# A change to a kernel

A Trainium2 kernel in Tile for eight cores. Each change is traced through the code before it is run; then its result is given, and at the end why.

## The inputs

From the reference program:

~~~python
D_MODEL = 1024
BATCH = 1
SEQ = 1024
DEPTH = 1
N_META = 16
HEAD_DIM = 64
CONV_WIDTH = D_MODEL // 4
CONV_HEADS = CONV_WIDTH // HEAD_DIM
CONV_K = 3
POOL_WIDTH = D_MODEL // 4
POOL_WINDOWS = (2, 4, 8, 16)
N_POOL_GROUPS = len(POOL_WINDOWS)
PG = POOL_WIDTH // N_POOL_GROUPS
ATTN_WIDTH = D_MODEL // 2
ATTN_HEADS = ATTN_WIDTH // HEAD_DIM
MIX_WIDTH = CONV_WIDTH + POOL_WIDTH + ATTN_WIDTH
IN_WIDTH = 3 * CONV_WIDTH + POOL_WIDTH + 3 * ATTN_WIDTH
D_FF = 4 * D_MODEL
Q_BLOCK = 128
EPS = 1e-6
SPLITS = (CONV_WIDTH, 2 * CONV_WIDTH, 3 * CONV_WIDTH,
          3 * CONV_WIDTH + POOL_WIDTH,
          3 * CONV_WIDTH + POOL_WIDTH + ATTN_WIDTH,
          3 * CONV_WIDTH + POOL_WIDTH + 2 * ATTN_WIDTH)
kernel_name = "hybrid_conv_pool_stickbreak_trunk"
_drawn_inputs = setup_float32
def setup_float32(seed: int = 0) -> dict:
    key = jax.random.key(0)
    ks = jax.random.split(key, 12)
    f32 = jnp.float32
    nrm = lambda k, s: jax.random.normal(k, s, f32)
    return {
        "x": nrm(ks[0], (BATCH, SEQ, D_MODEL)),
        "meta_tokens": nrm(ks[1], (N_META, D_MODEL)),
        "g_mix": 1.0 + 0.02 * nrm(ks[2], (DEPTH, D_MODEL)),
        "w_in": nrm(ks[3], (DEPTH, D_MODEL, IN_WIDTH)) * D_MODEL ** -0.5,
        "w_conv": nrm(ks[4], (DEPTH, CONV_K, CONV_WIDTH)) * CONV_K ** -0.5,
        "w_pool": nrm(ks[5], (DEPTH, N_POOL_GROUPS, PG, PG)) * PG ** -0.5,
        "pool_scale": 1.0 + 0.02 * nrm(ks[6], (DEPTH, POOL_WIDTH)),
        "w_out": nrm(ks[7], (DEPTH, MIX_WIDTH, D_MODEL)) * MIX_WIDTH ** -0.5,
        "g_mlp": 1.0 + 0.02 * nrm(ks[8], (DEPTH, D_MODEL)),
        "w_up": nrm(ks[9], (DEPTH, D_MODEL, D_FF)) * D_MODEL ** -0.5,
        "w_down": nrm(ks[10], (DEPTH, D_FF, D_MODEL)) * D_FF ** -0.5,
        "g_final": 1.0 + 0.02 * nrm(ks[11], (D_MODEL,)),
    }
def setup_float32(seed=0):
    import zlib
    import numpy as np
    out = dict(_drawn_inputs(seed))
    spreads = {}
    factors = {'meta_tokens': 2.744,
     'g_mix': 2.988,
     'pool_scale': 31.506,
     'g_mlp': 13.403,
     'g_final': 7.973}
    for name, (base, spread) in spreads.items():
        noise = np.random.default_rng([zlib.crc32(name.encode()), seed]).standard_normal(out[name].shape)
        drawn = base * np.exp(spread * noise) if base else spread * noise
        out[name] = __import__('jax').numpy.asarray(drawn.astype(out[name].dtype))
    for name, factor in factors.items():
        out[name] = (out[name] * factor).astype(out[name].dtype)
    return out
def setup_inputs():
    return {k: jnp.asarray(v).astype(jnp.bfloat16) for k, v in setup_float32(0).items()}
~~~

## The kernel

This version passes the check below.

~~~python
from contextlib import ExitStack
import numpy as np
import concourse.bass as bass
from concourse import mybir
from concourse.libnrt import PhysicalAddress, logical_to_physical_core_id
from concourse.masks import make_identity
from concourse.replica_groups import get_dma_mask_from_physical
F32 = mybir.dt.float32
BF = mybir.dt.bfloat16
AF = mybir.ActivationFunctionType
ALU = mybir.AluOpType
ET = mybir.EngineType
EPS = 1e-6
GROUP = [list(range(8))]
def input_shard_spec():
    return {
        "w_up": (None, None, "hbm"),
        "w_down": (None, None, "hbm"),
        "w_out": (None, None, "hbm"),
        "g_mlp": (None, "hbm"),
        "pool_scale": (None, "hbm"),
        "w_conv": (None, None, "hbm"),
        "w_pool": (None, "hbm", None, None),
        "g_final": ("hbm",),
    }
def target(arm, rank):
    logical = arm.logical - arm.logical % 8 + rank
    phys = logical_to_physical_core_id(logical, arm.node_id_4)
    mask = get_dma_mask_from_physical(arm.pa.phys, phys)
    return PhysicalAddress.from_phys(phys, node_id=arm.node_id_4), mask
def pieces_of(m):
    n = -(-(16 + 128 * m) // 512)
    base, extra = divmod(m, n)
    sizes = [base + (1 if j >= n - extra else 0) for j in range(n)]
    cuts, at = [], 0
    for s in sizes:
        cuts.append((at, at + s))
        at += s
    return cuts
def kernel(tc, ins, outs):
    nc = tc.nc
    x, meta, w_in = ins["x"], ins["meta_tokens"], ins["w_in"]
    w_up, w_down, w_out = ins["w_up"], ins["w_down"], ins["w_out"]
    out = outs[0]
    V, S, G, T, Y = nc.vector, nc.scalar, nc.gpsimd, nc.tensor, nc.sync
    pid = Y.partition_id()
    par = Y.snap(pid % 2)
    opar = Y.snap(1 - par)
    pair = Y.snap(pid // 2)
    pid_t = T.partition_id()
    win = T.snap((pid_t // 2) * 1024)
    coef = np.zeros((2, 128, 5), np.float32)
    for p in range(2):
        for half in range(2):
            w = (2, 4, 8, 16)[2 * p + half]
            for c, j in enumerate((0, 1, 2, 4, 8)):
                coef[p, 64 * half : 64 * half + 64, c] = (1.0 / w if j < w else 0.0) - (j == 0)
    coef_d = nc.inline_tensor(coef.reshape(256, 5))
    es = ExitStack()
    sb = es.enter_context(tc.sbuf_pool(name="sb", bufs=1))
    ring2 = es.enter_context(tc.sbuf_pool(name="ring2", bufs=2))
    ring3 = es.enter_context(tc.sbuf_pool(name="ring3", bufs=3))
    xpool = es.enter_context(tc.sbuf_pool(name="xp", bufs=5))
    xT = sb.tile([128, 9, 8, 128], BF, name="xT")
    yr = [sb.tile([128, 8, 64], BF, name=f"yr{t}") for t in range(2)]
    ycp_o = sb.tile([128, 2, 2, 128], BF, name="ycp_o")
    hT_o = [sb.tile([128, 4, 128], BF, name=f"hT_o{t}") for t in range(2)]
    hs_o = sb.tile([128, 2], F32, name="hs_o")
    mT_o = [[sb.tile([128, 8, 128], BF, name=f"mT_o{t}{i}") for i in range(2)] for t in range(2)]
    og = [sb.tile([128, 8, 257], mybir.dt.int32, name=f"og{t}") for t in range(2)]
    with es, tc.collective(
        replica_groups=GROUP,
        shared_outs=[
            xT[:, 5:9], yr[0][:], yr[1][:], ycp_o[:], hT_o[0][:], hT_o[1][:], hs_o[:],
            *[m[:] for mt in mT_o for m in mt], og[0][:], og[1][:],
        ],
        sems=13,
    ) as cc, tc.manual_schedule():
        S_X, S_A2A, S_YCP, S_H, S_HS, S_M, S_G = 0, 1, 3, 4, 6, 7, 11
        def pair_send(dst, src, sem):
            for arm in tc.SwitchCoreId([ET.Pool]):
                pa, mask = target(arm, (arm.logical % 8) ^ 1)
                cc.remote_dma(
                    dst, src, remote_sem=cc.sems[sem], pid=pa.pnc, routing_id=pa.rid, dma_engine_mask=mask
                )
                cc.wait_inc(cc.sems[sem], bin(mask).count("1"), acquire=[dst])
        recent = []
        def load(dst, src, paced=True):
            i = Y.dma_start(out=dst, in_=src)
            if paced and len(recent) >= 3:
                tc.add_manual_dep(
                    i.ins, recent[-3].ins.name,
                    mybir.DependencyInfo(mybir.DependencyClass.Sync, mybir.DependencyReason.DATA),
                    reason="pace",
                )
            recent.append(i)
            return i
        warm = sb.tile([1, 1], F32, name="warm")
        V.memset(warm[:], 0.0)
        xts = []
        def load_x(i):
            t_ = xpool.tile([128, 1024], BF, name="xt")
            load(t_[:], x[0, 128 * i : 128 * i + 128, :], False)
            xts.append(t_)
        load_x(0)
        S.activation(warm[:], warm[:], AF.Sigmoid)
        prow = sb.tile([20, 128], BF, name="prow")
        wblk = sb.tile([128, 128], BF, name="wblk")
        V.memset(wblk[:], 0.0)
        gf = sb.tile([128, 512], BF, name="gf")
        xm = sb.tile([16, 1024], BF, name="xm")
        for dst, src in (
            (prow[0:8, :], ins["g_mix"][0].rearrange("(a b) -> a b", b=128)),
            (prow[8:12, :], ins["g_mlp"][0].rearrange("(a b) -> a b", b=128)),
            (prow[12:13, :], ins["pool_scale"][:, :]),
            (prow[13:16, :], ins["w_conv"][0]),
            (xm[:], meta[:, :]),
        ):
            S.dma_start(out=dst, in_=src)
        ident = sb.tile([128, 128], BF, name="ident")
        make_identity(nc, ident[:])
        xo = sb.tile([128, 2, 512], BF, name="xo")
        xq = x[0].rearrange("(t q p) d -> q p t d", t=2, p=128)
        own = xpool.tile([128, 1024], BF, name="xt")
        load(own[:], xq[bass.ds(pair, 1), :, 1, :].rearrange("o p d -> (o p) d"), False)
        load(
            xo[:, 1, :], xq[bass.ds(pair, 1), :, 1, bass.ds(par * 512, 512)].rearrange("o p d -> (o p) d"), False
        )
        load(prow[16:20, :], ins["g_mix"][0].rearrange("(a b) -> a b", b=128)[bass.ds(par * 4, 4), :], False)
        load_x(1)
        w_ina = w_in[0].rearrange("(a p) n -> p a n", p=128)
        wqkv = sb.tile([128, 8, 192], BF, name="wqkv")
        for c in (1, 0, 2):
            load(wqkv[:, :, 64 * c : 64 * c + 64], w_ina[:, :, bass.ds(pid * 64 + (1024 + 512 * c), 64)], False)
        load_x(2)
        load_x(3)
        wcp = [ring2.tile([128, 4, 512], BF, name="wcp") for _ in range(2)]
        for c in (2, 1, 0, 3):
            for h in range(2):
                load(
                    wcp[h][:, :, 128 * c : 128 * c + 128],
                    w_ina[:, 4 * h : 4 * h + 4, bass.ds(par * 128 + 256 * c, 128)],
                )
        cf = sb.tile([128, 5], F32, name="cf")
        load(cf[:], coef_d[:][bass.ds(par * 128, 128), :])
        for g in range(2):
            load(
                wblk[64 * g : 64 * g + 64, 64 * g : 64 * g + 64], ins["w_pool"][0, g],
            )
        load(xo[:, 0, :], xq[bass.ds(pair, 1), :, 0, bass.ds(par * 512, 512)].rearrange("o p d -> (o p) d"))
        wo = sb.tile([128, 8, 512], BF, name="wo")
        wor = w_out[0]
        for k, row in enumerate((par * 128, par * 128 + 256, opar * 128, opar * 128 + 256)):
            load(wo[:, k, :], wor[bass.ds(row, 128), :])
        for h in range(2):
            load(
                wo[:, 4 + 2 * h : 6 + 2 * h, :],
                wor[512 + 256 * h : 768 + 256 * h, :].rearrange("(a p) n -> p a n", p=128),
            )
        load(gf[:], ins["g_final"][0:512].partition_broadcast(128))
        wu = [sb.tile([128, 8, 512], BF, name=f"wu{i}") for i in range(4)]
        w_upa = w_up[0].rearrange("(a p) n -> p a n", p=128)
        for i in range(4):
            for half, p_ in ((0, par), (1, opar)):
                for q in range(2):
                    load(
                        wu[i][:, 4 * half + 2 * q : 4 * half + 2 * q + 2, :],
                        w_upa[:, bass.ds(p_ * 4 + 2 * q, 2), 512 * i : 512 * i + 512],
                    )
        w_dna = w_down[0].rearrange("(a p) n -> p a n", p=128)
        wd = []
        def load_wd(i, tile_):
            p_ = par if i < 4 else opar
            for q in range(2):
                load(
                    tile_[:, 1024 * q : 1024 * q + 1024].rearrange("p (a n) -> p a n", a=2),
                    w_dna[:, bass.ds(p_ * 16 + (4 * (i % 4) + 2 * q), 2), :],
                )
            wd.append(tile_)
        for i in range(4):
            load_wd(i, sb.tile([128, 2048], BF, name=f"wd{i}"))
        mask = sb.tile([128, 128], BF, name="mask")
        G.memset(mask[:], 0.0)
        G.affine_select(
            out=mask[:], in_=mask[:], pattern=[[-1, 128]], compare_op=ALU.is_gt, fill=-30000.0, base=0,
            channel_multiplier=1,
        )
        mhalf = sb.tile([128, 8], F32, name="mhalf")
        G.memset(mhalf[:], -0.5)
        VV = sb.tile([128, 9, 64], BF, name="VV")
        G.memset(VV[:, 0, :], 0.0)
        NB = 3
        aa = [sb.tile([128, 9 * 128], BF, name=f"aa{i}") for i in range(NB)]
        for a_ in aa:
            G.memset(a_[:, 16:128], 0.0)
        mm = es.enter_context(tc.psum_pool(name="mm", bufs=3))
        pt = es.enter_context(tc.psum_pool(name="pt", bufs=2))
        pz = es.enter_context(tc.psum_pool(name="pz", bufs=2))
        pv = es.enter_context(tc.psum_pool(name="pv", bufs=1))
        ss = sb.tile([128, 6], F32, name="ss")
        rs = sb.tile([128, 6], F32, name="rs")
        srcs = [xm, *xts, own]
        def stat(i):
            n = 16 if i == 0 else 128
            junk = ring2.tile([128, 1024], BF, name="xn")
            S.activation(junk[0:n, :], srcs[i][0:n, :], AF.Square, accum_out=ss[0:n, i : i + 1])
        def rstd(i):
            n = 16 if i == 0 else 128
            G.tensor_scalar(rs[0:n, i : i + 1], ss[0:n, i : i + 1], 1.0 / 1024, EPS, ALU.mult, ALU.add)
            G.tensor_tensor(rs[0:n, i : i + 1], rs[0:n, i : i + 1], mhalf[0:n, 0:1], ALU.pow)
        xgs = sb.tile([128, 4, 128], BF, name="xgs")
        pc = sb.tile([128, 20], F32, name="pc")
        def params():
            pc_p = pt.tile([128, 20], BF, name="tp")
            T.transpose(pc_p[:], prow[:], ident[0:20, 0:20])
            V.tensor_copy(pc[:], pc_p[:])
        def own_tile():
            rstd(5)
            xn = ring2.tile([128, 1024], BF, name="xn")
            V.tensor_scalar(xn[:, 0:512], xo[:, 1, :], rs[:, 5:6], None, ALU.mult)
            tp = pt.tile([128, 8, 128], BF, name="tp")
            for k in range(4):
                T.transpose(tp[:, k, :], xn[:, 128 * k : 128 * k + 128], ident[:])
            for k in range(4):
                V.tensor_scalar(xgs[:, k, :], tp[:, k, :], pc[:, 16 + k : 17 + k], None, ALU.mult)
            inc = cc.remote_dma_broadcast_einops(
                xT[:, 5:9].rearrange("p j (h k) t -> p (j h) (k t)", h=2), xgs[:].rearrange("p k t -> p (k t)"),
                remote_sem=cc.sems[S_X], repeat="R p f -> S p R f",
            )
            cc.wait_inc(cc.sems[S_X], inc, acquire=[xT[:, 5:9]])
        def norm_tile(i):
            n = 16 if i == 0 else 128
            rstd(i)
            xn = ring2.tile([128, 1024], BF, name="xn")
            V.tensor_scalar(xn[0:n, :], srcs[i][0:n, :], rs[0:n, i : i + 1], None, ALU.mult)
            tp = pt.tile([128, 8, 128], BF, name="tp")
            for k in range(8):
                T.transpose(tp[:, k, 0:n], xn[0:n, 128 * k : 128 * k + 128], ident[0:n, 0:n])
            for k in range(8):
                V.tensor_scalar(xT[:, i, k, 128 - n : 128], tp[:, k, 0:n], pc[:, k : k + 1], None, ALU.mult)
        QT = sb.tile([64, 1024], BF, name="QT")
        KT = sb.tile([64, 1040], BF, name="KT")
        def project(t0, nt):
            if t0 == 0:
                kp = mm.tile([128, 512], F32, name="mm")
                for k in range(8):
                    T.matmul(
                        kp[0:64, 0:16], lhsT=wqkv[:, k, 64:128], rhs=xT[:, 0, k, 112:128],
                        start=(k == 0), stop=(k == 7),
                    )
                S.copy(KT[:, 0:16], kp[0:64, 0:16])
            n = 128 * nt
            qk = mm.tile([128, 512], F32, name="mm")
            for k in range(8):
                T.matmul(
                    qk[:, 0:n].rearrange("p (t n) -> p t n", t=nt), lhsT=wqkv[:, k, 0:128],
                    rhs=xT[:, 1 + t0 : 1 + t0 + nt, k, :], start=(k == 0), stop=(k == 7),
                )
            S.copy(QT[:, 128 * t0 : 128 * t0 + n], qk[0:64, 0:n])
            V.tensor_copy(KT[:, 16 + 128 * t0 : 16 + 128 * t0 + n], qk[64:128, 0:n])
            vp = mm.tile([128, 512], F32, name="mm")
            if t0 == 0:
                for k in range(8):
                    T.matmul(
                        vp[0:16, 256:320], lhsT=xT[:, 0, k, 112:128], rhs=wqkv[:, k, 128:192],
                        start=(k == 0), stop=(k == 7),
                    )
            for t in range(nt):
                for k in range(8):
                    T.matmul(
                        vp[:, 64 * t : 64 * t + 64], lhsT=xT[:, 1 + t0 + t, k, :], rhs=wqkv[:, k, 128:192],
                        start=(k == 0), stop=(k == 7),
                    )
            if t0 == 0:
                S.copy(VV[0:16, 0, :], vp[0:16, 256:320])
            S.copy(VV[:, 1 + t0 : 1 + t0 + nt, :].rearrange("p a b -> p (a b)"), vp[:, 0 : 64 * nt])
        ysrc = [sb.tile([128, 8, 64], BF, name=f"ysrc{t}") for t in range(2)]
        blocks = {}
        pieces = []
        for i in range(8):
            for b0, b1 in reversed(pieces_of(i + 1)):
                pieces.append((i, b0, b1))
        def stage_a(s):
            i, b0, b1 = pieces[s]
            diag = b1 == i + 1
            k0 = 0 if b0 == 0 else 16 + 128 * b0
            k1 = 16 + 128 * b1
            n = k1 - k0
            if diag:
                P_ = ring2.tile([128, 1041], F32, name="P")
                blocks[i] = P_
                V.memset(P_[:, k1 : k1 + 1], 1.0)
            P_ = blocks[i]
            a_ = aa[i % NB]
            z = pz.tile([128, 512], F32, name="z")
            if diag:
                T.matmul(
                    z[:, n - 128 : n], lhsT=ident[:], rhs=mask[:], start=True, stop=False, skip_group_check=True
                )
            T.matmul(
                z[:, 0:n], lhsT=QT[:, 128 * i : 128 * i + 128], rhs=KT[:, k0:k1], start=not diag, stop=True,
                skip_group_check=True,
            )
            p_ = ring2.tile([128, 512], F32, name="p")
            S.activation(p_[:, 0:n], z[:, 0:n], AF.Sigmoid, scale=-0.125)
            V.tensor_tensor_scan(
                P_[:, k0:k1][:, ::-1], p_[:, 0:n][:, ::-1], p_[:, 0:n][:, ::-1],
                1.0 if diag else P_[:, k1 : k1 + 1], ALU.mult, ALU.bypass,
            )
            if b0 == 0:
                G.tensor_tensor(a_[:, 0:16], P_[:, 1:17], P_[:, 0:16], ALU.subtract)
            kk = 16 + 128 * b0
            G.tensor_tensor(
                a_[:, 128 + 128 * b0 : 128 + 128 * b1], P_[:, kk + 1 : k1 + 1], P_[:, kk:k1], ALU.subtract
            )
        aTs = {}
        yvs = {}
        def stage_b(s):
            i, b0, b1 = pieces[s]
            lo = 0 if b0 == 0 else b0 + 1
            nb = b1 + 1 - lo
            tp = pt.tile([128, 8, 128], BF, name="tp")
            for b in range(nb):
                T.transpose(tp[:, b, :], aa[i % NB][:, 128 * (lo + b) : 128 * (lo + b) + 128], ident[:])
            aT = ring3.tile([128, 5, 128], BF, name="aT")
            S.copy(aT[:, 0:nb, :], tp[:, 0:nb, :])
            aTs[s] = aT
        def stage_c(s):
            i, b0, b1 = pieces[s]
            lo = 0 if b0 == 0 else b0 + 1
            nb = b1 + 1 - lo
            diag = b1 == i + 1
            if diag:
                yvs[i] = pv.tile([128, 64], F32, name="av")
            for b in reversed(range(nb)):
                T.matmul(
                    yvs[i][:], lhsT=aTs[s][:, b, :], rhs=VV[:, lo + b, :], start=(diag and b == nb - 1),
                    stop=(lo + b == 0),
                )
            if lo == 0:
                s0 = 2 * (i % 4)
                V.tensor_copy(
                    ysrc[i // 4][:, s0 : s0 + 2, :], yvs[i][:].unsqueeze(1).broadcast_to([128, 2, 64])
                )
        def send_y(t):
            inc = cc.remote_dma_broadcast_einops(
                yr[t][:], ysrc[t][:], remote_sem=cc.sems[S_A2A + t], rearrange="R p S f -> S p R f"
            )
            cc.wait_inc(cc.sems[S_A2A + t], inc, acquire=[yr[t][:]])
        dg = sb.tile([128, 3, 128], BF, name="dg")
        pw = sb.tile([128, 5, 128], BF, name="pw")
        ycp = sb.tile([128, 2, 2, 128], BF, name="ycp")
        cx = sb.tile([128, 2, 144], F32, name="cx")
        cs = sb.tile([128, 2, 144], BF, name="cs")
        cb = sb.tile([128, 2, 128], F32, name="cb")
        pin = sb.tile([128, 2, 144], BF, name="pin")
        xf = xT[:].rearrange("p j k t -> p (j k t)")
        def conv_weights():
            for j in range(3):
                G.tensor_scalar(dg[:, j, :], ident[:], pc[:, 13 + j : 14 + j], 1.0, ALU.mult, ALU.mult)
            for j in range(5):
                G.tensor_scalar(pw[:, j, :], wblk[:], cf[:, j : j + 1], 1.0, ALU.mult, ALU.mult)
        def cproj(c):
            ps_ = mm.tile([128, 512], F32, name="mm")
            for k in range(8):
                w_ = wcp[k // 4][:, k % 4, 128 * c : 128 * c + 128]
                for t in range(2):
                    T.matmul(
                        ps_[:, 144 * t + 16 : 144 * t + 144], lhsT=w_,
                        rhs=xf[:, bass.ds(win + (1024 * (1 + 4 * t) + 128 * k), 128)],
                        start=(k == 0 and t == 0), stop=(k == 7), skip_group_check=True,
                    )
                    T.matmul(
                        ps_[:, 144 * t : 144 * t + 16], lhsT=w_,
                        rhs=xf[:, bass.ds(win + (1024 * 4 * t + 128 * k + 112), 16)],
                        start=False, stop=(k == 7), skip_group_check=True,
                    )
            return ps_[:, 0:288].rearrange("p (t n) -> p t n", t=2)
        def conv_a():
            S.copy(cx[:], cproj(2))
        def conv_b():
            V.tensor_mul(cs[:], cproj(1), cx[:])
        def conv_c():
            S.copy(cb[:], cproj(0)[:, :, 16:144])
        def conv_d():
            S.copy(pin[:], cproj(3))
        psum2 = [sb.tile([128, 2, 144], BF, name=f"psum{w}") for w in (2, 4, 8)]
        def window_sums():
            for i, w in enumerate((1, 2, 4)):
                src = pin if i == 0 else psum2[i - 1]
                G.tensor_tensor(
                    psum2[i][:, :, 2 * w - 1 : 144], src[:, :, 2 * w - 1 : 144], src[:, :, w - 1 : 144 - w], ALU.add
                )
        def conv_e():
            cvp = mm.tile([128, 512], F32, name="mm")
            cv = cvp[:, 0:256].rearrange("p (t n) -> p t n", t=2)
            for j in range(3):
                T.matmul(cv, lhsT=dg[:, j, :], rhs=cs[:, :, 14 + j : 14 + j + 128], start=(j == 0), stop=(j == 2))
            V.tensor_mul(ycp[:, 0, :, :], cv, cb[:])
        def conv_f():
            plp = mm.tile([128, 512], F32, name="mm")
            pl = plp[:, 0:256].rearrange("p (t n) -> p t n", t=2)
            for c, (src, lag) in enumerate(((pin, 0), (pin, 1), (psum2[0], 2), (psum2[1], 4), (psum2[2], 8))):
                T.matmul(pl, lhsT=pw[:, c, :], rhs=src[:, :, 16 - lag : 144 - lag], start=(c == 0), stop=(c == 4))
            V.tensor_scalar(ycp[:, 1, :, :], pl, pc[:, 12:13], None, ALU.mult)
        h32 = sb.tile([128, 2, 512], F32, name="h32")
        hs = sb.tile([128, 2], F32, name="hs")
        hTm = [sb.tile([128, 4, 128], BF, name=f"hTm{t}") for t in range(2)]
        def hx(t):
            hp = mm.tile([128, 512], F32, name="mm")
            for k in range(4):
                src = ycp if k < 2 else ycp_o
                T.matmul(
                    hp[:], lhsT=src[:, k % 2, t, :], rhs=wo[:, k, :], start=(k == 0), stop=(k == 3)
                )
            V.tensor_add(h32[:, t, :], hp[:], xo[:, t, :])
        yTs = {}
        def y_transpose(t):
            tp = pt.tile([128, 8, 128], BF, name="tp")
            for c in range(4):
                T.transpose(tp[:, c, :], yr[t][:, 2 * c : 2 * c + 2, :].rearrange("p a b -> p (a b)"), ident[:])
            yT = ring2.tile([128, 512], BF, name="hb")
            V.tensor_copy(yT[:], tp[:, 0:4, :].rearrange("p a b -> p (a b)"))
            yTs[t] = yT
        hbs = {}
        def h_attn(t):
            hp = mm.tile([128, 512], F32, name="mm")
            for c in range(4):
                T.matmul(
                    hp[:], lhsT=yTs[t][:, 128 * c : 128 * c + 128], rhs=wo[:, 4 + c, :],
                    start=(c == 0), stop=(c == 3),
                )
            hb = ring2.tile([128, 512], BF, name="hb")
            V.tensor_add(hb[:], hp[:], h32[:, t, :])
            V.tensor_add(h32[:, t, :], hp[:], h32[:, t, :])
            hbs[t] = hb
        def h_transpose(t):
            tp = pt.tile([128, 8, 128], BF, name="tp")
            for k in range(4):
                T.transpose(tp[:, k, :], hbs[t][:, 128 * k : 128 * k + 128], ident[:])
            for k in range(4):
                V.tensor_scalar(hTm[t][:, k, :], tp[:, k, :], pc[:, 8 + k : 9 + k], None, ALU.mult)
            pair_send(hT_o[t][:], hTm[t][:], S_H + t)
            junk = ring2.tile([128, 512], BF, name="hb")
            S.activation(junk[:], h32[:, t, :], AF.Square, accum_out=hs[:, t : t + 1])
        mT = [[sb.tile([128, 8, 128], BF, name=f"mT{t}{i}") for i in range(2)] for t in range(2)]
        def mlp_up(t, g):
            ups = [mm.tile([128, 512], F32, name="mm") for _ in range(2)]
            for half in range(2):
                for j in range(2):
                    for kk in range(4 * half, 4 * half + 4):
                        src = hTm[t] if half == 0 else hT_o[t]
                        for f in range(4):
                            T.matmul(
                                ups[j][:, 128 * f : 128 * f + 128],
                                lhsT=wu[2 * g + j][:, kk, 128 * f : 128 * f + 128], rhs=src[:, kk % 4, :],
                                start=(kk == 0 and f == 0), stop=(kk == 7), skip_group_check=True,
                            )
            for j in range(2):
                rl = ring2.tile([128, 512], F32, name="p")
                S.activation(rl[:], ups[j][:], AF.Relu)
                V.tensor_mul(
                    mT[t][g][:, 4 * j : 4 * j + 4, :].rearrange("p a b -> p (a b)"), rl[:], rl[:]
                )
            pair_send(mT_o[t][g][:], mT[t][g][:], S_M + 2 * t + g)
        r2 = sb.tile([128, 2], F32, name="r2")
        def mlp_down(t):
            dp = mm.tile([128, 512], F32, name="mm")
            for k in range(32):
                src = mT[t][k // 8] if k < 16 else mT_o[t][(k - 16) // 8]
                T.matmul(
                    dp[:], lhsT=src[:, k % 8, :], rhs=wd[k // 4][:, 512 * (k % 4) : 512 * (k % 4) + 512],
                    start=(k == 0), stop=(k == 31),
                )
            h2 = ring2.tile([128, 512], F32, name="p")
            V.scalar_tensor_tensor(h2[:], dp[:], r2[:, t : t + 1], h32[:, t, :], ALU.mult, ALU.add)
            og_s = ring2.tile([128, 257], mybir.dt.int32, name="og_s")
            junk = ring2.tile([128, 512], BF, name="hb")
            S.activation(junk[:], h2[:], AF.Square, accum_out=og_s[:, 256:257].bitcast(F32))
            V.tensor_mul(og_s[:, 0:256].bitcast(BF), h2[:], gf[:])
            inc = cc.remote_dma_broadcast_einops(
                og[t][:], og_s[:], remote_sem=cc.sems[S_G + t], repeat="R p f -> S p R f"
            )
            cc.wait_inc(cc.sems[S_G + t], inc, acquire=[og[t][:]])
        def finish(t):
            st = sb.tile([128, 4], F32, name=f"st{t}")
            stv = og[t][:, :, 256:257].rearrange("p (a b) f -> p a b f", b=2).bitcast(F32)
            V.tensor_add(st[:].unsqueeze(2), stv[:, :, 0, :], stv[:, :, 1, :])
            V.tensor_scalar(st[:], st[:], 1.0 / 1024, EPS, ALU.mult, ALU.add)
            G.tensor_tensor(st[:], st[:], mhalf[:, 0:4], ALU.pow)
            for q in range(4):
                fin = xpool.tile([128, 1024], BF, name="xt")
                for hf in range(2):
                    src = og[t][:, 2 * q + hf, 0:256].bitcast(BF)
                    if hf == 0:
                        V.tensor_scalar(fin[:, 512 * hf : 512 * hf + 512], src, st[:, q : q + 1], None, ALU.mult)
                    else:
                        S.activation(fin[:, 512 * hf : 512 * hf + 512], src, AF.Copy, scale=st[:, q : q + 1])
                Y.dma_start(out=out[0, 512 * t + 128 * q : 512 * t + 128 * q + 128, :], in_=fin[:])
        for i in (1, 5, 0, 2, 3, 4):
            stat(i)
        params()
        norm_tile(1)
        own_tile()
        norm_tile(0)
        norm_tile(2)
        project(0, 2)
        conv_weights()
        norm_tile(3)
        norm_tile(4)
        stage_a(0)
        stage_a(1)
        project(2, 2)
        stage_a(2)
        stage_b(0)
        stage_a(3)
        stage_b(1)
        stage_c(0)
        stage_a(4)
        project(4, 4)
        fill = {
            2: conv_a, 3: conv_b, 4: conv_d, 5: conv_c, 6: conv_e, 7: conv_f,
            8: lambda: y_transpose(0), 9: lambda: hx(0), 10: lambda: h_attn(0), 11: lambda: hx(1),
            12: lambda: h_transpose(0),
        }
        late = {5: window_sums, 6: lambda: send_y(0), 8: lambda: pair_send(ycp_o[:], ycp[:], S_YCP)}
        for s in range(2, 14):
            if s + 3 < 14:
                stage_a(s + 3)
            if s in late:
                late[s]()
            if s in fill:
                fill[s]()
            if s == 11:
                for i in (4, 5):
                    load_wd(i, ring2.tile([128, 1041], F32, name="P")[:].bitcast(BF))
                for i in (6, 7):
                    load_wd(i, ring2.tile([128, 4, 512], BF, name="wcp")[:].rearrange("p a n -> p (a n)"))
            stage_b(s)
            stage_c(s - 1)
        stage_c(13)
        send_y(1)
        mlp_up(0, 0)
        y_transpose(1)
        h_attn(1)
        h_transpose(1)
        mlp_up(0, 1)
        pair_send(hs_o[:], hs[:], S_HS)
        mlp_up(1, 0)
        mlp_up(1, 1)
        V.tensor_add(r2[:], hs[:], hs_o[:])
        V.tensor_scalar(r2[:], r2[:], 1.0 / 1024, EPS, ALU.mult, ALU.add)
        V.reciprocal(r2[:], r2[:])
        mlp_down(0)
        finish(0)
        mlp_down(1)
        finish(1)
~~~

## The check

Each version is built for the chip and then run in the instruction-level simulator with its race detector on. The run must end, and the outputs must be finite and agree with the reference within bounds. A version can fail by a data race, a semaphore race, a deadlock, NaN or inf, wrong values, a read of memory that it has not written, or a refusal by the build. The simulator fills memory that was never written with NaN and refuses most reads of bytes that still belong to an earlier tile. Tile gives a tile its slot at its first write; tiles of one tag take their slots in the order in which the code first writes them, while other ready work may be reordered; a deadlock over slots is found when the kernel is built.

## Change 1, to the kernel above

~~~diff
--- before.py
+++ after.py
@@ -47,8 +47,12 @@
     par = Y.snap(pid % 2)
     opar = Y.snap(1 - par)
     pair = Y.snap(pid // 2)
-    pid_t = T.partition_id()
-    win = T.snap((pid_t // 2) * 1024)
+    pid_v = V.partition_id()
+    gcol = V.snap((pid_v % 2) * 4)
+    xcol = V.snap((pid_v % 2) * 512)
+    win_v = V.snap((pid_v // 2) * 1024)
+    pid_s = S.partition_id()
+    win_s = S.snap((pid_s // 2) * 1024)
     coef = np.zeros((2, 128, 5), np.float32)
     for p in range(2):
         for half in range(2):
@@ -104,35 +108,25 @@
             xts.append(t_)
         load_x(0)
         S.activation(warm[:], warm[:], AF.Sigmoid)
-        prow = sb.tile([20, 128], BF, name="prow")
+        pg = sb.tile([8, 128], BF, name="pg")
+        xm = sb.tile([16, 1024], BF, name="xm")
+        S.dma_start(out=pg[:], in_=ins["g_mix"][0].rearrange("(a b) -> a b", b=128))
+        S.dma_start(out=xm[:], in_=meta[:, :])
+        ident = sb.tile([128, 128], BF, name="ident")
+        make_identity(nc, ident[:])
         wblk = sb.tile([128, 128], BF, name="wblk")
         V.memset(wblk[:], 0.0)
-        gf = sb.tile([128, 512], BF, name="gf")
-        xm = sb.tile([16, 1024], BF, name="xm")
-        for dst, src in (
-            (prow[0:8, :], ins["g_mix"][0].rearrange("(a b) -> a b", b=128)),
-            (prow[8:12, :], ins["g_mlp"][0].rearrange("(a b) -> a b", b=128)),
-            (prow[12:13, :], ins["pool_scale"][:, :]),
-            (prow[13:16, :], ins["w_conv"][0]),
-            (xm[:], meta[:, :]),
-        ):
-            S.dma_start(out=dst, in_=src)
-        ident = sb.tile([128, 128], BF, name="ident")
-        make_identity(nc, ident[:])
         xo = sb.tile([128, 2, 512], BF, name="xo")
         xq = x[0].rearrange("(t q p) d -> q p t d", t=2, p=128)
         own = xpool.tile([128, 1024], BF, name="xt")
         load(own[:], xq[bass.ds(pair, 1), :, 1, :].rearrange("o p d -> (o p) d"), False)
-        load(
-            xo[:, 1, :], xq[bass.ds(pair, 1), :, 1, bass.ds(par * 512, 512)].rearrange("o p d -> (o p) d"), False
-        )
-        load(prow[16:20, :], ins["g_mix"][0].rearrange("(a b) -> a b", b=128)[bass.ds(par * 4, 4), :], False)
         load_x(1)
         w_ina = w_in[0].rearrange("(a p) n -> p a n", p=128)
         wqkv = sb.tile([128, 8, 192], BF, name="wqkv")
-        for c in (1, 0, 2):
+        for c in (1, 0):
             load(wqkv[:, :, 64 * c : 64 * c + 64], w_ina[:, :, bass.ds(pid * 64 + (1024 + 512 * c), 64)], False)
         load_x(2)
+        load(wqkv[:, :, 128:192], w_ina[:, :, bass.ds(pid * 64 + 2048, 64)], False)
         load_x(3)
         wcp = [ring2.tile([128, 4, 512], BF, name="wcp") for _ in range(2)]
         for c in (2, 1, 0, 3):
@@ -141,13 +135,15 @@
                     wcp[h][:, :, 128 * c : 128 * c + 128],
                     w_ina[:, 4 * h : 4 * h + 4, bass.ds(par * 128 + 256 * c, 128)],
                 )
+        prow = sb.tile([8, 128], BF, name="prow")
         cf = sb.tile([128, 5], F32, name="cf")
+        load(prow[5:8, :], ins["w_conv"][0])
+        load(prow[4:5, :], ins["pool_scale"][:, :])
         load(cf[:], coef_d[:][bass.ds(par * 128, 128), :])
         for g in range(2):
-            load(
-                wblk[64 * g : 64 * g + 64, 64 * g : 64 * g + 64], ins["w_pool"][0, g],
-            )
-        load(xo[:, 0, :], xq[bass.ds(pair, 1), :, 0, bass.ds(par * 512, 512)].rearrange("o p d -> (o p) d"))
+            load(wblk[64 * g : 64 * g + 64, 64 * g : 64 * g + 64], ins["w_pool"][0, g])
+        load(prow[0:4, :], ins["g_mlp"][0].rearrange("(a b) -> a b", b=128))
+        load(xo[:], xq[bass.ds(pair, 1), :, :, bass.ds(par * 512, 512)].rearrange("o p t d -> (o p) t d"))
         wo = sb.tile([128, 8, 512], BF, name="wo")
         wor = w_out[0]
         for k, row in enumerate((par * 128, par * 128 + 256, opar * 128, opar * 128 + 256)):
@@ -157,6 +153,7 @@
                 wo[:, 4 + 2 * h : 6 + 2 * h, :],
                 wor[512 + 256 * h : 768 + 256 * h, :].rearrange("(a p) n -> p a n", p=128),
             )
+        gf = sb.tile([128, 512], BF, name="gf")
         load(gf[:], ins["g_final"][0:512].partition_broadcast(128))
         wu = [sb.tile([128, 8, 512], BF, name=f"wu{i}") for i in range(4)]
         w_upa = w_up[0].rearrange("(a p) n -> p a n", p=128)
@@ -200,44 +197,53 @@
         ss = sb.tile([128, 6], F32, name="ss")
         rs = sb.tile([128, 6], F32, name="rs")
         srcs = [xm, *xts, own]
+        junks = []
         def stat(i):
             n = 16 if i == 0 else 128
-            junk = ring2.tile([128, 1024], BF, name="xn")
+            junk = sb.tile([128, 1024], BF, name="junk") if not junks else junks[0]
+            junks.append(junk)
             S.activation(junk[0:n, :], srcs[i][0:n, :], AF.Square, accum_out=ss[0:n, i : i + 1])
         def rstd(i):
             n = 16 if i == 0 else 128
             G.tensor_scalar(rs[0:n, i : i + 1], ss[0:n, i : i + 1], 1.0 / 1024, EPS, ALU.mult, ALU.add)
             G.tensor_tensor(rs[0:n, i : i + 1], rs[0:n, i : i + 1], mhalf[0:n, 0:1], ALU.pow)
         xgs = sb.tile([128, 4, 128], BF, name="xgs")
-        pc = sb.tile([128, 20], F32, name="pc")
-        def params():
-            pc_p = pt.tile([128, 20], BF, name="tp")
-            T.transpose(pc_p[:], prow[:], ident[0:20, 0:20])
-            V.tensor_copy(pc[:], pc_p[:])
-        def own_tile():
-            rstd(5)
+        gm = sb.tile([128, 8], F32, name="gm")
+        pc = sb.tile([128, 8], F32, name="pc")
+        def params(dst, src):
+            pc_p = pt.tile([128, 8], BF, name="tp")
+            T.transpose(pc_p[:], src[:], ident[0:8, 0:8])
+            V.tensor_copy(dst[:], pc_p[:])
+        xns = {}
+        tps = {}
+        def scaled(i):
+            n = 16 if i == 0 else 128
             xn = ring2.tile([128, 1024], BF, name="xn")
-            V.tensor_scalar(xn[:, 0:512], xo[:, 1, :], rs[:, 5:6], None, ALU.mult)
+            if i == 5:
+                V.tensor_scalar(xn[:, 0:512], own[:, bass.ds(xcol, 512)], rs[:, 5:6], None, ALU.mult)
+            else:
+                V.tensor_scalar(xn[0:n, :], srcs[i][0:n, :], rs[0:n, i : i + 1], None, ALU.mult)
+            xns[i] = xn
+        def transposed(i):
+            n = 16 if i == 0 else 128
             tp = pt.tile([128, 8, 128], BF, name="tp")
-            for k in range(4):
-                T.transpose(tp[:, k, :], xn[:, 128 * k : 128 * k + 128], ident[:])
-            for k in range(4):
-                V.tensor_scalar(xgs[:, k, :], tp[:, k, :], pc[:, 16 + k : 17 + k], None, ALU.mult)
+            for k in range(4 if i == 5 else 8):
+                T.transpose(tp[:, k, 0:n], xns[i][0:n, 128 * k : 128 * k + 128], ident[0:n, 0:n])
+            tps[i] = tp
+        def gained(i):
+            n = 16 if i == 0 else 128
+            if i == 5:
+                g_ = gm[:, bass.ds(gcol, 4)].unsqueeze(2).broadcast_to([128, 4, 128])
+                V.tensor_tensor(xgs[:], tps[i][:, 0:4, :], g_, ALU.mult)
+            else:
+                g_ = gm[:].unsqueeze(2).broadcast_to([128, 8, n])
+                V.tensor_tensor(xT[:, i, :, 128 - n : 128], tps[i][:, :, 0:n], g_, ALU.mult)
+        def send_x():
             inc = cc.remote_dma_broadcast_einops(
                 xT[:, 5:9].rearrange("p j (h k) t -> p (j h) (k t)", h=2), xgs[:].rearrange("p k t -> p (k t)"),
                 remote_sem=cc.sems[S_X], repeat="R p f -> S p R f",
             )
             cc.wait_inc(cc.sems[S_X], inc, acquire=[xT[:, 5:9]])
-        def norm_tile(i):
-            n = 16 if i == 0 else 128
-            rstd(i)
-            xn = ring2.tile([128, 1024], BF, name="xn")
-            V.tensor_scalar(xn[0:n, :], srcs[i][0:n, :], rs[0:n, i : i + 1], None, ALU.mult)
-            tp = pt.tile([128, 8, 128], BF, name="tp")
-            for k in range(8):
-                T.transpose(tp[:, k, 0:n], xn[0:n, 128 * k : 128 * k + 128], ident[0:n, 0:n])
-            for k in range(8):
-                V.tensor_scalar(xT[:, i, k, 128 - n : 128], tp[:, k, 0:n], pc[:, k : k + 1], None, ALU.mult)
         QT = sb.tile([64, 1024], BF, name="QT")
         KT = sb.tile([64, 1040], BF, name="KT")
         def project(t0, nt):
@@ -357,24 +363,26 @@
         xf = xT[:].rearrange("p j k t -> p (j k t)")
         def conv_weights():
             for j in range(3):
-                G.tensor_scalar(dg[:, j, :], ident[:], pc[:, 13 + j : 14 + j], 1.0, ALU.mult, ALU.mult)
+                G.tensor_scalar(dg[:, j, :], ident[:], pc[:, 5 + j : 6 + j], 1.0, ALU.mult, ALU.mult)
             for j in range(5):
                 G.tensor_scalar(pw[:, j, :], wblk[:], cf[:, j : j + 1], 1.0, ALU.mult, ALU.mult)
+        xw = sb.tile([128, 8, 2, 144], BF, name="xw")
+        def window(t):
+            for first, n, at in ((0, 16, 112), (1, 128, 0)):
+                base = 1024 * (4 * t + first)
+                if t == 0:
+                    src = xf[:, bass.ds(win_v + base, 1024)].rearrange("p (k n) -> p k n", k=8)[:, :, at : at + n]
+                    V.tensor_copy(xw[:, :, t, 16 * first : 16 * first + n], src)
+                else:
+                    src = xf[:, bass.ds(win_s + base, 1024)].rearrange("p (k n) -> p k n", k=8)[:, :, at : at + n]
+                    S.copy(xw[:, :, t, 16 * first : 16 * first + n], src)
         def cproj(c):
             ps_ = mm.tile([128, 512], F32, name="mm")
             for k in range(8):
-                w_ = wcp[k // 4][:, k % 4, 128 * c : 128 * c + 128]
-                for t in range(2):
-                    T.matmul(
-                        ps_[:, 144 * t + 16 : 144 * t + 144], lhsT=w_,
-                        rhs=xf[:, bass.ds(win + (1024 * (1 + 4 * t) + 128 * k), 128)],
-                        start=(k == 0 and t == 0), stop=(k == 7), skip_group_check=True,
-                    )
-                    T.matmul(
-                        ps_[:, 144 * t : 144 * t + 16], lhsT=w_,
-                        rhs=xf[:, bass.ds(win + (1024 * 4 * t + 128 * k + 112), 16)],
-                        start=False, stop=(k == 7), skip_group_check=True,
-                    )
+                T.matmul(
+                    ps_[:, 0:288], lhsT=wcp[k // 4][:, k % 4, 128 * c : 128 * c + 128],
+                    rhs=xw[:, k].rearrange("p t n -> p (t n)"), start=(k == 0), stop=(k == 7),
+                )
             return ps_[:, 0:288].rearrange("p (t n) -> p t n", t=2)
         def conv_a():
             S.copy(cx[:], cproj(2))
@@ -402,7 +410,7 @@
             pl = plp[:, 0:256].rearrange("p (t n) -> p t n", t=2)
             for c, (src, lag) in enumerate(((pin, 0), (pin, 1), (psum2[0], 2), (psum2[1], 4), (psum2[2], 8))):
                 T.matmul(pl, lhsT=pw[:, c, :], rhs=src[:, :, 16 - lag : 144 - lag], start=(c == 0), stop=(c == 4))
-            V.tensor_scalar(ycp[:, 1, :, :], pl, pc[:, 12:13], None, ALU.mult)
+            V.tensor_scalar(ycp[:, 1, :, :], pl, pc[:, 4:5], None, ALU.mult)
         h32 = sb.tile([128, 2, 512], F32, name="h32")
         hs = sb.tile([128, 2], F32, name="hs")
         hTm = [sb.tile([128, 4, 128], BF, name=f"hTm{t}") for t in range(2)]
@@ -439,7 +447,7 @@
             for k in range(4):
                 T.transpose(tp[:, k, :], hbs[t][:, 128 * k : 128 * k + 128], ident[:])
             for k in range(4):
-                V.tensor_scalar(hTm[t][:, k, :], tp[:, k, :], pc[:, 8 + k : 9 + k], None, ALU.mult)
+                V.tensor_scalar(hTm[t][:, k, :], tp[:, k, :], pc[:, k : k + 1], None, ALU.mult)
             pair_send(hT_o[t][:], hTm[t][:], S_H + t)
             junk = ring2.tile([128, 512], BF, name="hb")
             S.activation(junk[:], h32[:, t, :], AF.Square, accum_out=hs[:, t : t + 1])
@@ -497,20 +505,30 @@
                     else:
                         S.activation(fin[:, 512 * hf : 512 * hf + 512], src, AF.Copy, scale=st[:, q : q + 1])
                 Y.dma_start(out=out[0, 512 * t + 128 * q : 512 * t + 128 * q + 128, :], in_=fin[:])
-        for i in (1, 5, 0, 2, 3, 4):
+        order = (1, 5, 0, 2, 3, 4)
+        for i in order:
             stat(i)
-        params()
-        norm_tile(1)
-        own_tile()
-        norm_tile(0)
-        norm_tile(2)
-        project(0, 2)
+        for i in order[:3]:
+            rstd(i)
+        params(gm, pg)
+        scaled(1)
+        for j, i in enumerate(order):
+            if j + 1 < 6:
+                scaled(order[j + 1])
+            transposed(i)
+            gained(i)
+            if i == 0:
+                for ii in order[3:]:
+                    rstd(ii)
+                send_x()
+            if i == 3:
+                project(0, 2)
+                stage_a(0)
+                stage_a(1)
+        project(2, 2)
+        params(pc, prow)
         conv_weights()
-        norm_tile(3)
-        norm_tile(4)
-        stage_a(0)
-        stage_a(1)
-        project(2, 2)
+        window(0)
         stage_a(2)
         stage_b(0)
         stage_a(3)
@@ -518,6 +536,7 @@
         stage_c(0)
         stage_a(4)
         project(4, 4)
+        window(1)
         fill = {
             2: conv_a, 3: conv_b, 4: conv_d, 5: conv_c, 6: conv_e, 7: conv_f,
             8: lambda: y_transpose(0), 9: lambda: hx(0), 10: lambda: h_attn(0), 11: lambda: hx(1),
~~~

### Trace

1. Hunks in order.
 - Registers: `win` on the tensor queue goes; `gcol`, `xcol`, `win_v` (vector) and `win_s` (scalar) come.
 - Loads: `pg` [8,128] holds g_mix; `prow` shrinks to [8,128] and is filled on the sync queue; `wblk` memset moves; the V part of `wqkv` loads after x tile 2; `xo` becomes one load; `gf` is declared later.
 - Norm: `junk` becomes its own tile; `gm` [128,8] and `pc` [128,8]; `own_tile`/`norm_tile` split into `scaled`, `transposed`, `gained`, `send_x`.
 - Convolution: `xw` [128,8,2,144], `window(t)`, one matmul per k in `cproj`; `pc` columns renumbered.
 - Order: pipelined norm loop, `project(0, 2)` and two `stage_a` inside it, `params(pc, prow)` and `window(0)` after `project(2, 2)`, `window(1)` after `project(4, 4)`.

2. Do the registers stay on their own engines? `xcol` and `gcol` occur only in `V.tensor_scalar` and `V.tensor_tensor`; `win_v` only in `V.tensor_copy`; `win_s` only in `S.copy`. All are snapped. `win` and `pid_t` have no remaining use: `cproj` was the only reader. Ranges: `xcol` is 0 or 512 in a row of 1024, `gcol` is 0 or 4 in 8 columns. All fit.

3. Parameter columns. `prow[0:4]` is g_mlp, `prow[4:5]` pool_scale, `prow[5:8]` w_conv: all eight rows are written before `params(pc, prow)` transposes them with `ident[0:8, 0:8]`. Readers: `pc[:, 5 + j : 6 + j]` gives 5..7, `pc[:, 4:5]` the pool scale, `pc[:, k : k + 1]` with k 0..3 g_mlp. The count matches. `gm` comes from `pg`, eight rows of g_mix. The output [128,8] bf16 has unit step and even length, the form in which the PE transpose places each element at its own address.

4. Could the tensor queue block forever on `prow`? Its loads follow the eight `wcp` loads and are paced by earlier loads only. Their targets are fresh tiles, so no compute has to release a slot. The sync queue therefore reaches them. `wblk` memset still precedes its two `w_pool` loads in the code, so the dependency is in the right direction. The V slice of `wqkv` is written before `project(0, 2)`, the same 64 columns from `pid * 64 + 2048`.

5. `xo`: the source `xq[pair, :, :, par*512...]` has shape [1,128,2,512], flattened to [128,2,512]. That equals the tile, and t keeps its place. Its first reader is now `hx`; the early reader moved to `own[:, bass.ds(xcol, 512)]`, the same bytes of x, loaded before. Is `own` index 5? `srcs = [xm, *xts, own]` with four x tiles: yes.

6. Slots of `xn` (two) through the loop.
 - First trip: `scaled(1)` in slot 0, `scaled(5)` in slot 1, then `transposed(1)` and `gained(1)`.
 - Second trip: `scaled(0)` needs slot 0, whose reader `transposed(1)` was issued earlier.
 - Middle trip (i = 2): `scaled(3)` takes the slot of xn 0, already transposed.
 - Last (i = 4): no further tile.
 Vector waits on tensor only for transposes ahead in the tensor queue, so no cycle arises. Tag `tp` (two banks): gm, 1, 5, 0, 2, 3, 4, then pc; each slot is freed by a `gained` or copy issued before its reuse. `junk` is written only by scalar in order and never read.

7. Is `gained` legal? One input is PSUM (`tps`), the other SBUF fp32 `gm` with step 0 along tokens, and the output is bf16 SBUF. The PSUM page warns against two PSUM tensor inputs; there is one here. The shapes are [128,8,n], n = 16 or 128; for i = 5 [128,4,128] with only k < 4 transposed and read. `hx` already adds an fp32 PSUM input to bf16 `xo`, so mixed dtypes occur elsewhere. Values: column k of `gm` multiplies chunk k; for the own tile, chunk k has channel base `par*512 + 128k`, matching `gcol + k`.

8. `send_x` comes after `gained(5)` (previous trip) and after `rstd` of 2, 3 and 4 on the Pool queue. Those wait for scalar statistics issued before the loop, which wait for the x and `xm` loads. `rs` columns 1, 5, 0 were made before `scaled(1)`; columns 2..4 are written in trip i = 0, but `scaled(2)` is issued in that same trip: `scaled(order[j + 1])` at j = 2 runs before those `rstd` calls.

9. That needs care. At j = 2, i = 0, the first statement is `scaled(order[3])`, that is `scaled(2)`, which reads `rs[:, 2:3]`. The calls `for ii in order[3:]: rstd(ii)` come later in the same trip. `rstd(2)` was not issued earlier: `for i in order[:3]` covers 1, 5, 0 only. Does another line write column 2? `rs` is a fresh tile from `sb.tile([128, 6], F32, name="rs")`, written only in `rstd`. So the vector read precedes in program order the only write of those bytes.
 Dependencies follow program order, so the later `rstd(2)` is ordered after the read, as a write after a read. The read finds columns never written. Trip j = 3 reads column 3 and is fine; only tile 2 is hit.

10. What does it give? The simulator fills unwritten memory with NaN, and the check lists a read of memory not written as its own failure. Column 2 has no value on any schedule, so the read itself is met before any NaN could spread through `xn` and `xT`. The tile `rs` does have its slot by then, from `rstd(1)`.

11. Remaining places: `window`. Base is `1024 * (4*t + first)` plus up to 3072; the largest slice ends at 5120 + 3072 + 1024 = 9216 = 9·1024, inside xT. For pair 0, t = 0, first = 0 it reads only tokens 112..127 of tile 0, which `gained(0)` wrote. `xw` gets 0:16 and 16:144 for both t, all 288 columns, before `conv_a`. `window(1)` on scalar follows the copies of `project(4, 4)`, whose matmuls read the received tiles. `cproj` has one start per group, N = 288 in one bank.

12. Space: growth is `xw` 4608 + `junk` 2048 + `pg` 256 bytes, less a little. All tiles summed come to about 202800 bytes against about 208 KiB, so it fits by roughly 10 KB.

13. Weighing: the pipeline, columns, windows and space hold. The certain fault is `scaled(2)` reading `rs[:, 2:3]` before `rstd(2)` is issued, on every core and every schedule. The forecast is a refused read of unwritten memory; reporting it as NaN is the nearest alternative.

Verdict before the run: it reads memory that it has not written, or goes out of bounds (chance of passing: 4 in 100).

### Result

The version read memory that it had not written, or went out of bounds.

~~~text
concourse.bass_interp.WorkerFailure: Worker process crashed during simulation: 1 (exit code 1), 2 (exit code 1), 4 (exit code 1), 5 (exit code 1), 6 (exit code 1), 7 (exit code 1), 8 (exit code 1)
Worker 1 raised RuntimeError: Attempt to read data for sbuf tensor rs_248 (id: 52) accessed memory that's uninitialized
(The other workers' errors are in this exception's `raised`, and on stderr.)
~~~

## Trying a fix

Steps 8 and 9 already found this: the message's uninitialized `rs_248` is tile `rs`, whose column 2 `scaled(2)` reads in trip i = 0 before `rstd(2)` writes it. Columns 2..4 must be made one trip earlier, at i = 5, which also keeps the Pool order before `send_x`.

~~~diff
--- before.py
+++ after.py
@@ -518,5 +518,5 @@
             transposed(i)
             gained(i)
-            if i == 0:
+            if i == 5:
                 for ii in order[3:]:
                     rstd(ii)
~~~

At i = 5 the calls `rstd(2)`, `rstd(3)` and `rstd(4)` precede `scaled(2)`, so every read of `rs` follows its write, and their statistics come from `stat` calls before the loop. `send_x` moves with them but still follows `gained(5)`, which fills `xgs`. No tile or slot is added. The remaining risk is a second fault in `window` or the reworked projection, which the early stop hid; those lines trace clean. Chance of passing: 88 in 100.

The patched version passed the check.

The run confirms the cure, with every `rs` column written before its read (not run on a chip). "Columns 2..4 must be made one trip earlier" is too wide: only column 2 must, since 3 and 4 are first read at j = 3 and j = 4. The patch also moves `send_x` ahead of `gained(0)`, which the cause does not need; calling `rstd(2)` before the loop would leave it in place.

## Why change 1 failed

Tile takes dependencies from the order in which the code traces accesses, so a write traced after a read waits for it instead of feeding it. Before the change `norm_tile(i)` called `rstd(i)` ahead of its multiply, which kept producer before consumer. A chip would be harmed too: `srcs[2]`, the x tile that `load_x(1)` fetched, would be scaled by whatever bytes `rs` held (not run).

The trace in hindsight. Steps 8 and 9 decided it, by running the loop by hand. Recounted: the `xn` slots and the window's end at 9216 hold, and the patched version passed with the space of step 12 unchanged. Step 6's "Vector waits on tensor only for transposes" is too narrow: in trip i = 3 the `KT` copy of `project(0, 2)` waits for matmuls. Those are traced before it as well, so its conclusion of no cycle holds. The result settles step 10's choice, a refused read instead of NaN. Step 13's "on every core" follows from the code; the message lists seven workers, without 3, and prints only worker 1's text. The trace named no second fault, and the patched version keeps the windows, columns and space it closed.

To carry over. When a helper that computed a value just before using it is split and the use is pulled one trip ahead, list for each trip the index used and the index computed so far; a batch boundary must cover the look-ahead index too.
